# Hybrid decoder: convolution, spatial gating unit and two routed mixture-of-experts layers

A Trainium2 kernel in raw Bass, and a series of changes to it. Each change is traced through the code, then its result is given.

The large weights stream as numbered units of [128, 1024]: SP loads them in pairs into a ring of six slots during the convolution and eight after it. For each unit ACT copies `raw` to `hi` and posts `hi_ready`; DVE or Pool, as the table `POOL` says, writes `lo` and posts `lo_ready` or `lo_ready_p`; PE multiplies in three passes and posts `unit_used`, which frees the slot's `hi` and `lo`; the split into `lo` frees its `raw`. In each of the two expert layers ACT, DVE and PE normalise and route 512 tokens, and then run 16 experts of 112 slots, with optional overflow turns for heavier loads. Pool gathers token rows for each expert and scatters the results into `acc[layer]`. Every order between engines and DMAs comes from semaphore counts, many of them computed from the lists `LO_DVE`, `LO_POOL` and `INDEX`.

## The inputs

The reference program's inputs, by name, type and shape:

~~~text
x: float32 [1, 512, 1024]
a_w_in: float32 [1, 1024, 3072]
a_conv_w: float32 [1, 3, 1024]
a_w_out: float32 [1, 1024, 1024]
b_w_in: float32 [1, 1024, 4096]
b_ln_g: float32 [1, 2048]
b_ln_b: float32 [1, 2048]
b_ws: float32 [1, 8, 128, 128]
b_bs: float32 [1, 8, 128]
b_w_out: float32 [1, 2048, 1024]
router_w: float32 [1024, 16]
router_bias: float32 [16]
moe_w_gate: float32 [2, 16, 1024, 512]
moe_w_up: float32 [2, 16, 1024, 512]
moe_w_down: float32 [2, 16, 512, 1024]
ln_mix_g: float32 [2, 1024]
ln_mix_b: float32 [2, 1024]
ln_ffn_g: float32 [2, 1024]
ln_ffn_b: float32 [2, 1024]
~~~

## The kernel

This version passes the check below. Parts that the changes do not touch are left out, as marked.

~~~python
import concourse.bass as bass
from concourse import mybir
from contextlib import ExitStack
F32 = mybir.dt.float32
F32R = mybir.dt.float32r
BF16 = mybir.dt.bfloat16
I32 = mybir.dt.int32
ALU = mybir.AluOpType
ACT = mybir.ActivationFunctionType
AX = mybir.AxisListType
P = 128
D = 1024
S = 512
NT = S // P
KD = D // P
BANK = 512
E = 16
T = 112
TILES = -(-S // T)
G = 4
F = 512
KF = F // P
SGU = 2048
NC = SGU // P
H = 8
ALPHA = 4.0 ** 0.25
EPS = 1e-5
KB = 1024
UN = 1024
RING = 8
N_CONV = 3 * KD
CRING = 6
OUT0 = N_CONV
GU, DN = KD, KF
EU = GU + DN
MOE = [OUT0 + KD, 0]
# ... lines 37 to 40 left out
UNITS = MOE[1] + E * EU
def gu0(layer, e):
    return MOE[layer] + (0 if e == 0 else GU + EU * (e - 1))
def dn0(layer, e):
    return MOE[layer] + (GU + EU * e + GU if e < E - 1 else GU + EU * e)
def slot_of(n):
    return n % CRING if n < N_CONV else (n + CRING - N_CONV % RING) % RING
def before(n):
    back = CRING if n < N_CONV else RING
    m = n - back
    return m if m >= 0 and slot_of(m) == slot_of(n) else None
def pool_owned():
    own = [False] * UNITS
    for layer in (0, 1):
        for k in range(GU - 1):
            own[gu0(layer, 0) + k] = True
        for e in range(1, E):
            own[gu0(layer, e) + 3] = True
        for e in range(E):
            own[dn0(layer, e) + 3] = True
    return own
POOL = pool_owned()
LO_DVE = [sum(not x for x in POOL[:n + 1]) for n in range(UNITS)]
LO_POOL = [sum(POOL[:n + 1]) for n in range(UNITS)]
INDEX = list(range(UNITS))
def pair_count():
    seen, out = [0] * (RING // 2), []
# ... lines 68 to 71 left out
PAIRS = pair_count()
# ... lines 73 to 76 left out
class Chain:
# ... lines 78 to 82 left out
    def sync(self):
        self.eng.wait_ge(self.sem, self.n if isinstance(self.i, int) else self.i * self.per + self.n)
    def step(self, ins):
        self.post(ins)
        self.sync()
    def enter(self, i, per):
        self.i, self.per, self.start = i, per, self.n
# ... lines 90 to 96 left out
def hybrid_decoder(nc, x, x_t, w_dense0, w_moe, w_dense1, conv_w, router_w, router_bias,
                   w_s, b_s, v_gain, v_bias, ln_par, out):
    ctx = ExitStack()
    with ctx:
# ... lines 101 to 118 left out
        X = place("X", [P, NT, D], F32, 80 * KB)
# ... lines 120 to 127 left out
        U = place("U", [P, NC, S], F32, 32 * KB)
        V = place("V", [P, NC, NT, P], F32, 64 * KB)
# ... lines 130 to 188 left out
        def scratch(layer):
            at_ = 70 * KB if layer == 0 else wcT_at - zone
            out = {}
            for name, shape, dt in (
                    ("sig", [E, P], F32),
                    ("biased", [P, E], F32),
                    ("beats", [P, G, G, 2, G], F32),
                    ("rank", [P, E], F32),
                    ("top2", [P, E], F32),
                    ("gsc", [P, G], F32),
                    ("gbeats", [P, G, 2, G], F32),
                    ("grank", [P, G], F32),
                    ("most_f", [P, 1], F32),
                    ("by_slot", [P, E, 6], F32),
                    ("gsum", [P, NT], F32),
                    ("gates", [P, NT, E], F32),
                    ("place_", [P, NT, E], F32)):
                size = 4
                for d in shape[1:]:
                    size *= d
                if name == "by_slot" and layer == 0:
                    at_ = 60 * KB
                tensor = nc.alloc_sbuf_tensor_at(f"{name}{layer}", shape, dt, offset=zone + at_)
                at_ += -(-size // 32) * 32
                out[name] = tensor
            return out
        scr = [scratch(0), scratch(1)]
        ps = ctx.enter_context(nc.psum_tensor("ps", [P, 8, BANK], F32))
        x_rows = nc.dram_tensor("x_rows", [S, D], F32)
        x_mid = nc.dram_tensor("x_mid", [S, D], F32)
        acc = [nc.dram_tensor(f"acc{l}", [S + P, D], F32) for l in (0, 1)]
        def sem(name):
            return ctx.enter_context(nc.semaphore(name))
        raw_in = [sem(f"raw_in{s}") for s in range(RING // 2)]
# ... lines 223 to 307 left out
        def split_hi(act, n, step=0, i=0):
            s = slot_of(n)
            if n % 2 == 0:
                act.wait_ge(raw_in[s // 2], at(PAIRS, n, step, i) * 16)
            if before(n) is not None:
                act.wait_ge(unit_used, at(INDEX, before(n), step, i) + 1)
            nc.scalar.activation(hi[:, s, :], raw[:, s, :], ACT.Copy).then_inc(hi_ready, 1)
        def split_lo(eng, n, step=0, i=0, count=None):
            s = slot_of(n)
            eng.wait_ge(hi_ready, at(INDEX, n, step, i) + 1 if count is None else count)
            eng.tensor_tensor(lo[:, s, :], raw[:, s, :], hi[:, s, :], ALU.subtract) \
               .then_inc(lo_ready_p if POOL[n] else lo_ready, 1)
        def passes(out_, a_hi, a_lo, b_hi, b_lo, first, last):
            nc.tensor.matmul(out_, a_hi, b_hi, start=first, stop=False)
            nc.tensor.matmul(out_, a_hi, b_lo, start=False, stop=False)
            return nc.tensor.matmul(out_, a_lo, b_hi, start=False, stop=last)
        TRB = (2, 0)
        LGB = (4, 2)
        IDB = (5, 3)
        TR_MIX, TR_FFN = (0, 4 * NT), 2 * NT
# ... lines 328 to 368 left out
        EP = EU // 2
# ... lines 370 to 372 left out
        def overflow_pool(pool, layer, spare):
            o, load = over[layer], heavy(pool, layer)
            chain = Chain(pool, o.pool)
            def expert(turn, e):
                q = e + E * (turn - 1)
                src = idx[:, e:e + 1] if isinstance(e, int) else idx[:, bass.ds(e, 1)]
                chain.step(nc.gpsimd.tensor_copy(idx_col[:, 0:1], src))
                used = q * EP
                if not isinstance(e, int):
                    pool.reg_mov(spare, used)
                    used = spare
                pool.wait_ge(xrow_out[0], 16 * (layer + 1))
                gather(pool, 0, 0).then_inc(o.xg, 16)
                for k in range(EP):
                    if k >= 2:
                        pool.wait_ge(o.used, q * EP + (k - 1))
                    elif not is_zero(q):
                        pool.wait_ge(o.used, used)
                    pool.dma_start(w_over[:, k % 2, :], w_moe[layer, e, k, :, :]).then_inc(o.w[k % 2], 16)
                pool.wait_ge(o.yo, q + 1)
                over_ = (q + 1) * 16
                if not isinstance(e, int):
                    pool.reg_mov(spare, over_)
                    over_ = spare
                pool.wait_ge(y_out, 16 * E * (layer + 1))
                scatter(pool, layer, y_over[0:T, :], idx_col[0:T, 0:1]).then_inc(o.out, 16)
                pool.wait_ge(o.out, over_)
            for turn in range(1, TILES):
                with pool.If(load > T * turn):
                    pool.wait_ge(xgT_ready, E * (layer + 1))
                    pool.wait_ge(o.idx, turn)
                    expert(turn, 0)
                    with pool.Fori(0, E - 1) as i:
                        chain.enter(i, 1)
                        expert(turn, i + 1)
                    chain.leave(E - 1)
        def overflow_dve(dve, layer):
            o, load = over[layer], heavy(dve, layer)
            chain = Chain(dve, o.dve)
            for turn in range(1, TILES):
                q0 = E * (turn - 1)
                with dve.If(load > T * turn):
                    dve.wait_ge(hT_lo_ready, E * (layer + 1))
                    dve.wait_ge(gates_done, layer + 1)
                    chain.step(nc.vector.tensor_scalar(scr[layer]["place_"][:, :, :], posm[:, :, :], float(T * turn), None,
                                                       ALU.subtract))
                    for t in range(NT):
                        if t:
                            dve.wait_ge(o.ids, NT * (turn - 1) + t)
# ... lines 422 to 434 left out
        def overflow_act(act, layer):
            o, load = over[layer], heavy(act, layer)
            def expert(turn, e):
                q = e + E * (turn - 1)
                act.wait_ge(o.tr, q + 1)
                nc.scalar.activation(x_over[:, :, 0:T], slots(ps[:, 5:7, :]), ACT.Copy).then_inc(o.xo, 1)
                act.wait_ge(o.used, q * EP + GU // 2)
                nc.scalar.activation(sgate[0:T, :], ps[0:T, 0, :], ACT.Silu).then_inc(o.silu, 1)
                act.wait_ge(o.hT, q + 1)
                nc.scalar.activation(h_over[:, :, 0:T], slots(ps[:, 4:5, :]), ACT.Copy).then_inc(o.hTo, 1)
                act.wait_ge(o.used, q * EP + EP)
                if not is_zero(q):
                    act.wait_ge(o.out, q * 16)
                weight = slot_gate[0:T, e:e + 1] if isinstance(e, int) else slot_gate[0:T, bass.ds(e, 1)]
                nc.scalar.activation(y_over[0:T, :], ps[0:T, 2:4, :].rearrange("p b n -> p (b n)"), ACT.Copy,
                                     scale=weight).then_inc(o.yo, 1)
            for turn in range(1, TILES):
                with act.If(load > T * turn):
                    expert(turn, 0)
                    with act.Fori(0, E - 1) as i:
                        expert(turn, i + 1)
                    act.wait_ge(o.out, 16 * E * turn)
# ... lines 457 to 499 left out
        def _(sp):
# ... lines 501 to 504 left out
            def load_pair(n, src, step=0, i=0):
                s = slot_of(n)
                if before(n) is not None:
                    m = before(n)
                    if POOL[m] != POOL[m + 1]:
                        first = lo_count(sp, m, step, i, counts[0])
                        second = lo_count(sp, m + 1, step, i, counts[1])
                        sp.wait_ge(lo_sem(m), first)
                        sp.wait_ge(lo_sem(m + 1), second)
                    else:
# ... lines 515 to 527 left out
            def experts(layer):
                def expert_pair(c, i, k):
                    e = plus(c, i)
                    return w_moe[layer, e if isinstance(e, int) else sp.snap(e), k, :, :]
                def turn(e, i=0):
                    step = 0 if isinstance(i, int) else 2 * EU
                    for k in range(GU // 2):
                        load_pair(gu0(layer, e + 1) + 2 * k, expert_pair(e + 1, i, k), step, i)
                    for k in range(DN // 2):
                        load_pair(dn0(layer, e) + 2 * k, expert_pair(e, i, GU // 2 + k), step, i)
                for k in range(GU // 2):
                    load_pair(gu0(layer, 0) + 2 * k, w_moe[layer, 0, k, :, :])
                turn(0)
                turn(1)
                with sp.Fori(0, 6) as i:
                    turn(2, i)
                    turn(3, i)
                turn(14)
                for k in range(DN // 2):
                    load_pair(dn0(layer, E - 1) + 2 * k, w_moe[layer, E - 1, GU // 2 + k, :, :])
# ... lines 548 to 555 left out
        def _(pool):
# ... lines 557 to 583 left out
            def fetch(layer, c, i=0, later=None):
# ... lines 585 to 590 left out
                if later is not None:
                    pool.reg_mov(spare, later)
                pool.wait_ge(xrow_out[0], 16 * (layer + 1))
                gather(pool, b, b).then_inc(xg_in[b], 16)
            def add_out(layer, c, i=0, later=None):
# ... lines 596 to 601 left out
                if later is not None:
                    pool.reg_mov(spare, later)
                pool.wait_ge(acc_out, 16 * (NT + 1) * (layer + 1))
                scatter(pool, layer, y[0:T, c % 2, :], out_col[0:T, :]).then_inc(y_out, 16)
            def experts(layer):
                for k in range(GU):
                    if POOL[gu0(layer, 0) + k]:
                        split_lo(pool, gu0(layer, 0) + k)
                for t in range(NT):
                    pool.wait_ge(xrow_out[t], 16 * (layer + 1))
                pool.wait_ge(idx_ready, layer + 1)
                for e in range(3):
                    fetch(layer, e)
                def turn(e, i=0):
                    g, d = gu0(layer, e + 1) + 3, dn0(layer, e) + 3
                    if isinstance(i, int):
                        if e + 3 < E:
                            fetch(layer, e + 3)
                        split_lo(pool, g)
                        if e:
                            add_out(layer, e - 1)
                        split_lo(pool, d)
                    else:
                        fetch(layer, e + 3, i, later=at(INDEX, g, 2 * EU, i) + 1)
                        split_lo(pool, g, 2 * EU, i, count=spare)
                        add_out(layer, e - 1, i, later=at(INDEX, d, 2 * EU, i) + 1)
                        split_lo(pool, d, 2 * EU, i, count=spare)
                turn(0)
                with pool.Fori(0, 6) as i:
                    chain.enter(i, 4)
                    turn(1, i)
                    turn(2, i)
                chain.leave(6)
                turn(13)
                turn(14)
                split_lo(pool, dn0(layer, E - 1) + 3)
                add_out(layer, E - 2)
                add_out(layer, E - 1)
# ... lines 640 to 646 left out
        def _(act):
# ... lines 648 to 650 left out
            def preload(func):
                preloads.step(nc.scalar.activation(warm[:, :], eps[:, :], func))
# ... lines 653 to 667 left out
            copy(ws_sum[:, :, :].rearrange("p h i -> p (h i)"),
                 ps[:, 2:4, :].rearrange("p b n -> p (b n)")).then_inc(ws_copied, 1)
            def conv_tile(c, i, ahead):
                j = plus(c, i)
                for n in ahead[:-1]:
                    split_hi(act, n, CRING, i)
                act.wait_ge(unit_used, plus(3 * c + 3, i, 6))
                if c:
                    act.wait_ge(bz_ready, j)
# ... lines 677 to 686 left out
            conv_tile(7, 0, (29, 30, 31))
            def params(layer, which, dst):
                for k in range(2):
                    act.dma_start(dst[:, k, :], ln_par[layer, which, k, :].partition_broadcast(P)).then_inc(par_in, 16)
            def root(q, t):
                act.wait_ge(var_ready, q + 1)
                nc.scalar.activation(std[:, t:t + 1], mv[:, t, 1:2], ACT.Sqrt, bias=eps[:, :]).then_inc(std_ready, 1)
            def router_in(layer, t):
                act.wait_ge(normed, 8 * layer + t + 1)
                act.dma_start(x_rows[t * P:(t + 1) * P, :], X[:, t, :]).then_inc(xrow_out[t], 16)
                for h in range(2):
                    act.wait_ge(tr_ready, TR_MIX[layer] + 2 * t + h + 1)
                    if h == 0 and t:
                        act.wait_ge(logit_ready, NT * layer + t)
                    copy(xTt[layer][:, 4 * h:4 * h + 4, :],
                         ps[:, TRB[layer] + h, :].rearrange("p (k s) -> p k s", k=4)).then_inc(tr_taken, 1)
            def scores(layer, t):
                if t < NT - 1:
                    preload(ACT.Sigmoid)
                act.wait_ge(logit_ready, NT * layer + t + 1)
                nc.scalar.activation(scr[layer]["sig"][:, :], ps[0:E, TRB[layer], 0:P], ACT.Sigmoid).then_inc(sig_ready, 1)
            def residual(layer, t):
                act.wait_ge(xrow_out[t], 16 * (layer + 1))
                act.wait_ge(normed, 8 * layer + t + 1)
                preloads.step(nc.scalar.activation(X[:, t, :], X[:, t, :], ACT.Copy, scale=ALPHA))
                act.dma_start(acc[layer][t * P:(t + 1) * P, :], X[:, t, :]).then_inc(acc_out, 16)
                if t == 0:
                    act.dma_start(acc[layer][S:S + P, :], X[:, t, :]).then_inc(acc_out, 16)
            def norm_and_route(layer):
                def ahead(first, n):
                    for k in range(first, first + n):
                        split_hi(act, gu0(layer, 0) + k)
                preload(ACT.Sqrt)
                root(8 * layer, 0)
                router_in(layer, 0)
                scores(layer, 0)
                preload(ACT.Sqrt)
                root(8 * layer + 1, 1)
                router_in(layer, 1)
                preload(ACT.Sqrt)
                root(8 * layer + 2, 2)
                scores(layer, 1)
                residual(layer, 0)
                router_in(layer, 2)
                residual(layer, 1)
                ahead(0, 2)
                scores(layer, 2)
                preload(ACT.Sqrt)
                ahead(2, 1)
                root(8 * layer + 3, 3)
                ahead(3, 2)
                router_in(layer, 3)
                preload(ACT.Sigmoid)
                residual(layer, 2)
                scores(layer, 3)
                ahead(5, 3)
            def experts(layer):
                m0 = E * layer
                def x_hi(c, i=0):
                    act.wait_ge(xgT_ready, plus(c + m0 + 1, i))
                    copy(xgT_hi[:, :, 0:T], slots(ps[:, 5:7, :])).then_inc(xgT_hi_ready, 1)
                def silu(c, step=0, i=0):
                    act.wait_ge(unit_used, at(INDEX, gu0(layer, c) + GU - 1, step, i) + 1)
                    if c + m0:
                        act.wait_ge(hid_ready, plus(c + m0, i))
                    nc.scalar.activation(sgate[0:T, :], ps[0:T, 0, :], ACT.Silu).then_inc(silu_ready, 1)
                def h_hi(c, i=0):
                    act.wait_ge(hT_ready, plus(c + m0 + 1, i))
                    copy(hT_hi[:, :, 0:T], slots(ps[:, 4:5, :])).then_inc(hT_hi_ready, 1)
                def y_copy(c, step=0, i=0):
                    act.wait_ge(unit_used, at(INDEX, dn0(layer, c) + DN - 1, step, i) + 1)
                    e, n = plus(c, i), plus(c + m0 - 1, i)
                    if c + m0 >= 2:
# ... lines 760 to 763 left out
                    nc.scalar.activation(y[0:T, c % 2, :], ps[0:T, 2:4, :].rearrange("p b n -> p (b n)"), ACT.Copy,
                                         scale=weight).then_inc(y_copied, 1)
                def turn(e, i=0, more_x=True):
                    step = 0 if isinstance(i, int) else 2 * EU
                    n0 = gu0(layer, e + 1) + GU
                    for k in range(GU - 1):
                        split_hi(act, n0 + k, step, i)
                    silu(e + 1, step, i)
                    if more_x:
                        x_hi(e + 2, i)
                    for k in range(GU - 1, EU):
                        if n0 + k < UNITS:
                            split_hi(act, n0 + k, step, i)
                    y_copy(e, step, i)
                    h_hi(e + 1, i)
                preload(ACT.Silu)
                x_hi(0)
                residual(layer, 3)
                params(layer, 1, ffn_par)
                for k in range(GU - 1):
                    split_hi(act, gu0(layer, 1) + k)
                silu(0)
                x_hi(1)
                split_hi(act, gu0(layer, 1) + GU - 1)
                h_hi(0)
                turn(0)
                turn(1)
                with act.Fori(0, 6) as i:
                    turn(2, i)
                    turn(3, i)
                turn(14, more_x=False)
# ... lines 795 to 798 left out
            def finish(layer, t):
                act.wait_ge(normed, 8 * layer + 4 + t + 1)
                if layer == 1:
                    act.dma_start(out[t * P:(t + 1) * P, :], X[:, t, :]).then_inc(out_done, 16)
# ... lines 803 to 807 left out
                         ps[:, TRB[0] + h, :].rearrange("p (k s) -> p k s", k=4)).then_inc(xt_hi, 1)
            def combine(layer):
                act.wait_ge(acc_out, 16 * (NT + 1) * (layer + 1))
                act.wait_ge(y_out, 16 * E * (layer + 1))
                for t in range(NT):
                    act.dma_start(X[:, t, :], acc[layer][t * P:(t + 1) * P, :]).then_inc(acc_in[t], 16)
                preload(ACT.Sqrt)
                for t in range(NT):
                    root(8 * layer + 4 + t, t)
                    finish(layer, t)
            params(0, 0, mix_par[0])
            norm_and_route(0)
            experts(0)
            overflow_act(act, 0)
            combine(0)
            nc.scalar.activation(warm[:, :], eps[:, :], ACT.Gelu).then_inc(u_copied, 1)
            with act.Fori(0, 2) as i:
                for a in range(8):
                    act.wait_ge(unit_used, plus(U0 + a + 1, i, 8))
                    nc.scalar.activation(tile_of(U, plus(a, i, 8)), ps[:, a % 2, :], ACT.Gelu).then_inc(u_copied, 1)
                    split_hi(act, U0 + 8 + a, RING, i)
            act.wait_ge(xmid_out, 16 * NT)
            for nb in range(4):
                for t in range(NT):
                    if t < NT - 1:
                        act.wait_ge(v_ready, (NT - 1) * nb + t + 1)
                    else:
                        act.wait_ge(unit_used, V0 + 4 * nb + 4)
                    nc.scalar.activation(V[:, 4 * nb:4 * nb + 4, t, :],
                                         ps[:, (nb % 2) * 4 + t, :].rearrange("p (j c) -> p j c", j=4),
# ... lines 838 to 844 left out
            for t in (2, 3):
                nc.scalar.activation(V[:, :, t, :], V[:, :, t, :], ACT.Identity, scale=rstd[:, t:t + 1],
                                     bias=nmr[:, t:t + 1]).then_inc(v_normed_a, 1)
            for j in range(NC):
                act.wait_ge(g_ready, j + 1)
                copy(gated(j)[0], U[:, j, :]).then_inc(g_hi_ready, 1)
                if j >= 3 and j % 2:
                    split_hi(act, SO0 + 8 + (j - 3) // 2)
            act.dma_start(X[:, :, :], x_mid.ap().rearrange("(t p) d -> p t d", p=P)).then_inc(x_back, 16)
            act.wait_ge(g_lo_ready, NC)
            params(1, 0, mix_par[1])
            split_hi(act, SO0 + 15)
            norm_and_route(1)
            experts(1)
            overflow_act(act, 1)
            combine(1)
            act.wait_ge(out_done, 16 * NT)
        @block.vector
        def _(dve):
            chain = Chain(dve, dve_step)
            def own_lo(n, step=0, i=0):
                if not POOL[n]:
                    split_lo(dve, n, step, i)
            for c in range(4):
                dve.wait_ge(xt_hi, c + 1)
                nc.vector.tensor_tensor(xT_lo[:, 2 * c:2 * c + 2, :], xT_raw[:, 2 * c:2 * c + 2, :],
# ... lines 871 to 877 left out
            dve.wait_ge(xt_lo, 4)
            def conv_tile(c, i, ahead):
                j = plus(c, i)
                for n in ahead[:-1]:
# ... lines 882 to 906 left out
            def norm(q, t, par, n_par):
# ... lines 908 to 917 left out
                nc.vector.scalar_tensor_tensor(out=X[:, t, :], in0=X[:, t, :], scalar=rstd[:, t:t + 1],
                                               in1=par[:, 1, :], op0=ALU.mult, op1=ALU.add).then_inc(normed, 1)
            def mix_norm(layer, t):
                if t < NT - 1:
                    dve.wait_ge(mix_ready, (NT - 1) * layer + t + 1)
                else:
                    dve.wait_ge(unit_used, gu0(layer, 0))
                if layer == 0:
                    dve.wait_ge(x_in, 16)
# ... lines 927 to 934 left out
            def route(layer, t):
                dve.wait_ge(s_ready, NT * layer + t + 1)
                src = ps[:, LGB[layer], P:P + E]
                chain.post(nc.vector.tensor_copy(score[:, t, :], src))
                chain.step(nc.vector.tensor_tensor(scr[layer]["biased"][:, :], src, rbias[:, :], ALU.add))
                by_g = scr[layer]["biased"][:, :].rearrange("p (g i) -> p g i", g=G)
                other = by_g[:, :, None, :].to_broadcast([P, G, G, G])
                mine = by_g[:, :, :, None].to_broadcast([P, G, G, G])
                chain.post(nc.vector.tensor_tensor(scr[layer]["beats"][:, :, :, 0, :], other, mine, ALU.is_gt))
                chain.step(nc.vector.tensor_tensor(scr[layer]["beats"][:, :, :, 1, :], other, mine, ALU.is_equal))
                chain.step(nc.vector.tensor_tensor(scr[layer]["beats"][:, :, :, 1, :], scr[layer]["beats"][:, :, :, 1, :],
                                                   earlier[:, None, :, :].to_broadcast([P, G, G, G]), ALU.mult))
                chain.step(nc.vector.reduce_sum(scr[layer]["rank"][:, :], scr[layer]["beats"][:, :, :, :, :].rearrange("p g i a j -> p (g i) (a j)"),
                                                axis=AX.X))
                chain.step(nc.vector.scalar_tensor_tensor(out=scr[layer]["top2"][:, :], in0=scr[layer]["rank"][:, :], scalar=2.0, in1=scr[layer]["biased"][:, :],
                                                          op0=ALU.is_lt, op1=ALU.mult))
                chain.step(nc.vector.reduce_sum(scr[layer]["gsc"][:, :], scr[layer]["top2"][:, :].rearrange("p (g i) -> p g i", g=G), axis=AX.X))
                other = scr[layer]["gsc"][:, None, :].to_broadcast([P, G, G])
                mine = scr[layer]["gsc"][:, :, None].to_broadcast([P, G, G])
                chain.post(nc.vector.tensor_tensor(scr[layer]["gbeats"][:, :, 0, :], other, mine, ALU.is_gt))
                chain.step(nc.vector.tensor_tensor(scr[layer]["gbeats"][:, :, 1, :], other, mine, ALU.is_equal))
                chain.step(nc.vector.tensor_tensor(scr[layer]["gbeats"][:, :, 1, :], scr[layer]["gbeats"][:, :, 1, :], earlier[:, :, :], ALU.mult))
                chain.step(nc.vector.reduce_sum(scr[layer]["grank"][:, :], scr[layer]["gbeats"][:, :, :, :].rearrange("p i a j -> p i (a j)"), axis=AX.X))
                chain.step(nc.vector.scalar_tensor_tensor(out=order[:, t, :].rearrange("p (g i) -> p g i", g=G),
                                                          in0=scr[layer]["grank"][:, :, None].to_broadcast([P, G, G]), scalar=4.0,
                                                          in1=scr[layer]["rank"][:, :].rearrange("p (g i) -> p g i", g=G),
                                                          op0=ALU.mult, op1=ALU.add))
                nc.vector.tensor_scalar(sel[:, t, :], order[:, t, :], 2.0, None, ALU.is_lt).then_inc(sel_ready, 1)
                dve.wait_ge(pos_ready, NT * layer + t + 1)
                chain.step(nc.vector.tensor_tensor(posm[:, t, :], sel[:, t, :], ps[:, LGB[layer], 160:160 + E], ALU.mult))
                slots_hot(dve, hot[layer][t], posm, t).then_inc(hot_ready, 1)
            def route_ids(layer):
                dve.wait_ge(ids_ready, NT * layer + NT)
                chain.step(nc.vector.tensor_copy(scr[layer]["by_slot"][:, :, 0:3],
                                                 ps[:, IDB[layer], 0:3 * E].rearrange("p (e a) -> p e a", a=3)))
                rows_by_slot(chain, layer).then_inc(idx_ready, 1)
# ... lines 971 to 984 left out
            def slot_gates(layer):
                dve.wait_ge(gates_by_slot, layer + 1)
                chain.step(nc.vector.tensor_copy(scr[layer]["by_slot"][:, :, 3:6],
                                                 ps[:, 7, 0:3 * E].rearrange("p (e a) -> p e a", a=3)))
                gates_of_slots(chain, layer).then_inc(slot_gate_ready, 1)
            def norm_and_route(layer):
                mix_norm(layer, 0)
                for t in range(1, NT):
                    mix_norm(layer, t)
                    route(layer, t - 1)
                route(layer, NT - 1)
                route_ids(layer)
                own_lo(gu0(layer, 0) + GU - 1)
            def experts(layer):
                m0 = E * layer
                def x_lo(c, i=0):
                    dve.wait_ge(xgT_hi_ready, plus(c + m0 + 1, i))
                    nc.vector.tensor_tensor(xgT_lo[:, :, 0:T], slots(ps[:, 5:7, :]), xgT_hi[:, :, 0:T], ALU.subtract) \
                             .then_inc(xgT_lo_ready, 1)
                def hidden(c, i=0):
                    dve.wait_ge(silu_ready, plus(c + m0 + 1, i))
                    if c + m0:
                        dve.wait_ge(hT_ready, plus(c + m0, i))
                    nc.vector.tensor_tensor(hid[0:T, :], sgate[0:T, :], ps[0:T, 1, :], ALU.mult).then_inc(hid_ready, 1)
                def h_lo(c, i=0):
                    dve.wait_ge(hT_hi_ready, plus(c + m0 + 1, i))
                    nc.vector.tensor_tensor(hT_lo[:, :, 0:T], slots(ps[:, 4:5, :]), hT_hi[:, :, 0:T], ALU.subtract) \
                             .then_inc(hT_lo_ready, 1)
                def turn(e, i=0, more_x=True):
                    step = 0 if isinstance(i, int) else 2 * EU
                    n0 = gu0(layer, e + 1) + GU
                    for k in range(GU - 1):
                        own_lo(n0 + k, step, i)
                    hidden(e + 1, i)
                    if more_x:
                        x_lo(e + 2, i)
                    for k in range(GU - 1, EU):
                        if n0 + k < UNITS:
                            own_lo(n0 + k, step, i)
                    h_lo(e + 1, i)
                x_lo(0)
                route_gates(layer)
                for k in range(GU - 1):
                    own_lo(gu0(layer, 1) + k)
                hidden(0)
                slot_gates(layer)
                x_lo(1)
                own_lo(gu0(layer, 1) + GU - 1)
                h_lo(0)
                turn(0)
                turn(1)
                with dve.Fori(0, 6) as i:
                    turn(2, i)
                    turn(3, i)
                turn(14, more_x=False)
                if layer == 0:
                    for k in range(4):
                        own_lo(U0 + 4 + k)
            def combine(layer):
                def x_lo(t):
                    for h in range(2):
                        dve.wait_ge(xt_hi, 4 + 2 * t + h + 1)
                        dst = slice(4 * h, 4 * h + 4), slice(t * P, (t + 1) * P)
                        nc.vector.tensor_tensor(xT_lo[:, dst[0], dst[1]],
                                                ps[:, TRB[0] + h, :].rearrange("p (k s) -> p k s", k=4),
                                                xT_hi[:, dst[0], dst[1]], ALU.subtract).then_inc(xt_lo, 1)
                for t in range(NT):
                    dve.wait_ge(acc_in[t], 16 * (layer + 1))
                    norm(8 * layer + 4 + t, t, ffn_par, 2 + 2 * layer)
                    if layer == 0 and t:
                        x_lo(t - 1)
                if layer == 0:
                    x_lo(NT - 1)
# ... lines 1058 to 1081 left out
            for t in (0, 1):
                nc.vector.tensor_scalar(V[:, :, t, :], V[:, :, t, :], mv[:, t, 0:1], rstd[:, t:t + 1],
                                        ALU.subtract, ALU.mult).then_inc(v_normed, 1)
            for k in range(4):
                own_lo(V0 + 20 + k)
            dve.wait_ge(bs_in, 16)
            dve.wait_ge(ws_copied, 2)
            def g_lo(j):
                dve.wait_ge(g_hi_ready, j + 1)
                nc.vector.tensor_tensor(gated(j)[1], U[:, j, :], gated(j)[0], ALU.subtract).then_inc(g_lo_ready, 1)
            for j in range(NC):
                h = j // 2
# ... lines 1094 to 1110 left out
            dve.wait_ge(x_back, 16)
            dve.wait_ge(unit_used, SO0 + 8)
            for t in range(NT):
                nc.vector.scalar_tensor_tensor(out=X[:, t, 0:BANK], in0=X[:, t, 0:BANK], scalar=ALPHA, in1=ps[:, t, :],
# ... lines 1115 to 1121 left out
        def _(pe):
# ... lines 1123 to 1133 left out
            def conv_tile(c, i=0):
# ... lines 1135 to 1137 left out
                for g in range(3):
# ... lines 1139 to 1141 left out
                    for k in range(KD):
# ... lines 1143 to 1145 left out
                        ins = passes(ps[:, 3 * (c % 2) + g, :], hi[:, s, w], lo[:, s, w], xT_hi[:, k, :], xT_lo[:, k, :],
                                     k == 0, k == KD - 1)
                    ins.then_inc(unit_used, 1)
            conv_tile(0)
            conv_tile(1)
# ... lines 1151 to 1153 left out
            def mix(layer, t, between):
# ... lines 1155 to 1159 left out
                for m, (k, h, n) in enumerate(steps):
# ... lines 1161 to 1181 left out
                    if t == NT - 1 and last_of_unit:
                        ins.then_inc(unit_used, 1)
                    elif t < NT - 1 and m == len(steps) - 1:
                        ins.then_inc(mix_ready, 1)
# ... lines 1186 to 1188 left out
            def turn_tile(q, t, bank):
                pe.wait_ge(normed, q + 1)
                for h in range(2):
                    for k in range(4):
# ... lines 1193 to 1210 left out
            def ids(layer, t):
                pe.wait_ge(hot_ready, NT * layer + t + 1)
                sum_by_slot(hot[layer][t], IDB[layer], t, 0, 3).then_inc(ids_ready, 1)
            def sum_by_slot(onehot, bank, t, first, n):
                for e in range(E):
                    ins = nc.tensor.matmul(ps[0:T, bank, n * e:n * (e + 1)], onehot[:, e, :],
# ... lines 1217 to 1224 left out
            def mix_and_route(layer):
                T = lambda t: lambda: turn_tile(8 * layer + t, t, TRB[layer])
                L = lambda t: lambda: logits(layer, t)
                B = lambda t: lambda: by_token(layer, t)
                C = lambda t: lambda: positions(layer, t)
                I = lambda t: lambda: ids(layer, t)
# ... lines 1231 to 1240 left out
            def experts(layer):
                m0 = E * layer
                def turn_x(c, i=0):
                    pe.wait_ge(xg_in[c % 2], plus(16 * ((c + m0) // 2 + 1), i, 16))
                    if c + m0:
                        pe.wait_ge(xgT_lo_ready, plus(c + m0, i))
                    for k in range(KD):
                        ins = nc.tensor.transpose(ps[:, 5 + k // 4, (k % 4) * P:(k % 4) * P + T],
                                                  xg[0:T, c % 2, k * P:(k + 1) * P], ident[0:T, 0:T])
                    ins.then_inc(xgT_ready, 1)
                def gate_up(c, step=0, i=0):
# ... lines 1252 to 1254 left out
                    for k in range(GU):
# ... lines 1256 to 1258 left out
                        for h in range(2):
                            cols = slice(h * F, (h + 1) * F)
                            ins = passes(ps[0:T, h, :], xgT_hi[:, k, 0:T], xgT_lo[:, k, 0:T], hi[:, s, cols], lo[:, s, cols],
                                         k == 0, k == GU - 1)
                        ins.then_inc(unit_used, 1)
                def turn_h(c, i=0):
                    pe.wait_ge(hid_ready, plus(c + m0 + 1, i))
                    if c + m0:
                        pe.wait_ge(hT_lo_ready, plus(c + m0, i))
                    for k in range(KF):
                        ins = nc.tensor.transpose(ps[:, 4, k * P:k * P + T], hid[0:T, k * P:(k + 1) * P],
                                                  ident[0:T, 0:T])
                    ins.then_inc(hT_ready, 1)
                def down(c, step=0, i=0):
# ... lines 1273 to 1275 left out
                    for k in range(DN):
# ... lines 1277 to 1279 left out
                        for h in range(2):
                            cols = slice(h * BANK, (h + 1) * BANK)
                            ins = passes(ps[0:T, 2 + h, :], hT_hi[:, k, 0:T], hT_lo[:, k, 0:T], hi[:, s, cols], lo[:, s, cols],
                                         k == 0, k == DN - 1)
                        ins.then_inc(unit_used, 1)
                def turn(e, i=0, more_x=True):
                    step = 0 if isinstance(i, int) else 2 * EU
                    gate_up(e + 1, step, i)
                    if more_x:
                        turn_x(e + 2, i)
                    down(e, step, i)
                    turn_h(e + 1, i)
                turn_x(0)
                gate_up(0)
                turn_x(1)
                gates_to_slots(layer)
                turn_h(0)
                turn(0)
                turn(1)
                with pe.Fori(0, 6) as i:
                    turn(2, i)
                    turn(3, i)
                turn(14, more_x=False)
                down(15)
            mix_and_route(0)
            experts(0)
            overflow_pe(pe, 0, sum_by_slot)
            for t in range(NT):
                if t:
# ... lines 1309 to 1311 left out
            with pe.Fori(0, 2) as i:
                for a in range(8):
# ... lines 1314 to 1319 left out
                    for k in range(KD):
                        w = slice(k * P, (k + 1) * P)
                        ins = passes(ps[:, a % 2, :], hi[:, s, w], lo[:, s, w], xT_hi[:, k, :], xT_lo[:, k, :],
                                     k == 0, k == KD - 1)
                    ins.then_inc(unit_used, 1)
            pe.wait_ge(u_copied, NC + 1)
            for nb in range(4):
                for m in range(4):
                    n, s = V0 + 4 * nb + m, slot_of(V0 + 4 * nb + m)
                    wait_lo(pe, n)
                    for kk in range(2):
                        k = 2 * m + kk
                        for t in range(NT):
# ... lines 1333 to 1335 left out
                            ins = passes(ps[:, (nb % 2) * 4 + t, :], xT_hi[:, k, tok], xT_lo[:, k, tok],
                                         hi[:, s, cols], lo[:, s, cols], k == 0, k == KD - 1)
                            if k == KD - 1 and t < NT - 1:
                                ins.then_inc(v_ready, 1)
                    ins.then_inc(unit_used, 1)
            def spatial(j):
                if j >= 2:
                    pe.wait_ge(sg_taken, j - 1)
                for t in range(NT):
                    ins = nc.tensor.matmul(ps[:, 4 + j % 2, t * P:(t + 1) * P], V[:, j, t, :], wcT[:, j // 2, :],
                                           start=True, stop=True)
                ins.then_inc(sg_ready, 1)
            pe.wait_ge(v_normed, 2)
            pe.wait_ge(v_normed_a, 2)
            for j in range(4):
                spatial(j)
            for m in range(8):
                n, s = SO0 + m, slot_of(SO0 + m)
                pe.wait_ge(g_lo_ready, 2 * m + 2)
                wait_lo(pe, n)
                for kk in range(2):
                    k = 2 * m + kk
                    for t in range(NT):
                        tok, cols = slice(t * P, (t + 1) * P), slice(kk * BANK, (kk + 1) * BANK)
                        a_hi, a_lo = (part[:, tok] for part in gated(k))
                        ins = passes(ps[:, t, :], a_hi, a_lo, hi[:, s, cols], lo[:, s, cols], k == 0, k == NC - 1)
                ins.then_inc(unit_used, 1)
                for j in (2 * m + 4, 2 * m + 5):
                    if j < NC:
                        spatial(j)
            pe.wait_ge(sg_taken, NC)
            mix_and_route(1)
            experts(1)
            overflow_pe(pe, 1, sum_by_slot)
def _pairs(units):
    n = units.shape[0] // 2
    return units.reshape(n, 2, P, UN).transpose(0, 2, 1, 3).reshape(n, P, 2 * UN)
def kernel(**inputs):
    import numpy as np
    from concourse import bacc
    from concourse.bass_utils import run_bass_kernel_spmd
    a = {k: np.asarray(v) for k, v in inputs.items()}
# ... lines 1378 to 1406 left out
    for name, v in data.items():
        v = np.ascontiguousarray(v)
        arrays["in_" + name] = v
        args.append(nc.dram_tensor("in_" + name, v.shape, mybir.dt.from_np(v.dtype), kind="ExternalInput").ap())
    out = nc.dram_tensor("out", [S, D], F32, kind="ExternalOutput").ap()
# ... lines 1412 to 1415 left out
~~~

## The check

Each version is built for the chip and then run in the instruction-level simulator with its race detector on. The run must end, and the outputs must be finite and agree with the reference within bounds. A version can fail by a data race (a PSUM bank conflict among them), a semaphore race, a deadlock, NaN or inf, wrong values, a read of memory that it has not written, or a refusal by the build. The simulator fills memory that was never written with NaN and refuses most reads of bytes that still belong to an earlier tile.

## Change 1, to the kernel above

~~~diff
--- before.py
+++ after.py
@@ -52,7 +52,7 @@
 def pool_owned():
     own = [False] * UNITS
     for layer in (0, 1):
-        for k in range(GU - 1):
+        for k in (1, 3, 5, 7):
             own[gu0(layer, 0) + k] = True
         for e in range(1, E):
             own[gu0(layer, e) + 3] = True
@@ -705,14 +705,14 @@
                     preload(ACT.Sigmoid)
                 act.wait_ge(logit_ready, NT * layer + t + 1)
                 nc.scalar.activation(scr[layer]["sig"][:, :], ps[0:E, TRB[layer], 0:P], ACT.Sigmoid).then_inc(sig_ready, 1)
-            def residual(layer, t):
-                act.wait_ge(xrow_out[t], 16 * (layer + 1))
-                act.wait_ge(normed, 8 * layer + t + 1)
-                preloads.step(nc.scalar.activation(X[:, t, :], X[:, t, :], ACT.Copy, scale=ALPHA))
-                act.dma_start(acc[layer][t * P:(t + 1) * P, :], X[:, t, :]).then_inc(acc_out, 16)
-                if t == 0:
-                    act.dma_start(acc[layer][S:S + P, :], X[:, t, :]).then_inc(acc_out, 16)
             def norm_and_route(layer):
+                def residual(t):
+                    act.wait_ge(xrow_out[t], 16 * (layer + 1))
+                    act.wait_ge(normed, 8 * layer + t + 1)
+                    preloads.step(nc.scalar.activation(X[:, t, :], X[:, t, :], ACT.Copy, scale=ALPHA))
+                    act.dma_start(acc[layer][t * P:(t + 1) * P, :], X[:, t, :]).then_inc(acc_out, 16)
+                    if t == 0:
+                        act.dma_start(acc[layer][S:S + P, :], X[:, t, :]).then_inc(acc_out, 16)
                 def ahead(first, n):
                     for k in range(first, first + n):
                         split_hi(act, gu0(layer, 0) + k)
@@ -726,20 +726,20 @@
                 preload(ACT.Sqrt)
                 root(8 * layer + 2, 2)
                 scores(layer, 1)
-                residual(layer, 0)
+                residual(0)
                 router_in(layer, 2)
-                residual(layer, 1)
-                ahead(0, 2)
                 scores(layer, 2)
                 preload(ACT.Sqrt)
-                ahead(2, 1)
                 root(8 * layer + 3, 3)
-                ahead(3, 2)
+                ahead(0, 2)
                 router_in(layer, 3)
                 preload(ACT.Sigmoid)
-                residual(layer, 2)
+                ahead(2, 1)
                 scores(layer, 3)
-                ahead(5, 3)
+                residual(1)
+                ahead(3, GU - 3)
+                residual(2)
+                residual(3)
             def experts(layer):
                 m0 = E * layer
                 def x_hi(c, i=0):
@@ -778,8 +778,6 @@
                     h_hi(e + 1, i)
                 preload(ACT.Silu)
                 x_hi(0)
-                residual(layer, 3)
-                params(layer, 1, ffn_par)
                 for k in range(GU - 1):
                     split_hi(act, gu0(layer, 1) + k)
                 silu(0)
@@ -817,6 +815,7 @@
                     finish(layer, t)
             params(0, 0, mix_par[0])
             norm_and_route(0)
+            params(0, 1, ffn_par)
             experts(0)
             overflow_act(act, 0)
             combine(0)
@@ -855,6 +854,7 @@
             params(1, 0, mix_par[1])
             split_hi(act, SO0 + 15)
             norm_and_route(1)
+            params(1, 1, ffn_par)
             experts(1)
             overflow_act(act, 1)
             combine(1)
@@ -994,7 +994,6 @@
                     route(layer, t - 1)
                 route(layer, NT - 1)
                 route_ids(layer)
-                own_lo(gu0(layer, 0) + GU - 1)
             def experts(layer):
                 m0 = E * layer
                 def x_lo(c, i=0):
@@ -1022,7 +1021,12 @@
                         if n0 + k < UNITS:
                             own_lo(n0 + k, step, i)
                     h_lo(e + 1, i)
+                first = gu0(layer, 0)
+                own_lo(first)
+                own_lo(first + 2)
                 x_lo(0)
+                own_lo(first + 4)
+                own_lo(first + 6)
                 route_gates(layer)
                 for k in range(GU - 1):
                     own_lo(gu0(layer, 1) + k)
@@ -1292,8 +1296,8 @@
                 turn_x(0)
                 gate_up(0)
                 turn_x(1)
+                turn_h(0)
                 gates_to_slots(layer)
-                turn_h(0)
                 turn(0)
                 turn(1)
                 with pe.Fori(0, 6) as i:
~~~

The change alternates the first expert's `split_lo` units between Pool and DVE, and reorders `residual`, `params`, `ahead`, `own_lo` and `turn_h(0)` on their engines. Two things are to be checked: whether `lo_ready` and `lo_ready_p` reach the counts `load_pair` and `gate_up(0)` wait for with no cycle through `hi_ready`, and whether `turn_h(0)` ahead of `gates_to_slots` agrees with DVE's order of `hidden(0)`, `slot_gates` and `h_lo(0)`.

`POOL` is true for units 1, 3, 5 and 7 of the first expert, which Pool's loop splits; `own_lo(first)`, `own_lo(first + 2)`, `own_lo(first + 4)` and `own_lo(first + 6)` take the rest. In layer 0 these are units 32 to 39, so `lo_ready` goes from 32 to `LO_DVE[38]` = 36 and `lo_ready_p` from 0 to `LO_POOL[39]` = 4. `load_pair` for unit 40 finds owners of 32 and 33 unequal and waits for both counts. ACT's eight `split_hi` wait for SP's loads and for the `mix` units eight earlier. DVE's `x_lo(0)`, between units 34 and 36, needs `turn_x(0)`, which PE issues before `gate_up(0)`. That needs Pool's first gather, behind Pool's four splits and `idx_ready`; ACT posts the eight `hi_ready` ahead of `x_hi(0)`, and DVE posts `idx_ready` ahead of unit 32. Each count is reached without a circle.

`turn_h(0)` waits for `hid_ready` 1, or 17 in layer 1. DVE posts it in `hidden(0)`, ahead of `slot_gates(layer)`, which waits for `gates_by_slot`. PE therefore passes `turn_h(0)` and goes on to `gates_to_slots(layer)`. `h_lo(0)` comes last on DVE, behind `x_lo(1)`, whose `turn_x(1)` precedes `turn_h(0)` on PE. The transposes write bank 4 and `slot_gates` reads bank 7, so both orders agree. Each `residual(t)` still follows `router_in(layer, t)`, which waits for tile t's transposes, and the four `params` calls keep their order.

Verdict: it passes the check.

Result: the version passed the check.

## Change 2, on top of change 1

~~~diff
--- before.py
+++ after.py
@@ -52,7 +52,7 @@
 def pool_owned():
     own = [False] * UNITS
     for layer in (0, 1):
-        for k in (1, 3, 5, 7):
+        for k in range(GU - 1):
             own[gu0(layer, 0) + k] = True
         for e in range(1, E):
             own[gu0(layer, e) + 3] = True
~~~

The change marks the first expert's units 0 to 6 as Pool-owned in each layer, in place of units 1, 3, 5 and 7, and leaves every `own_lo` call where it is. Two things are to be checked: whether each of the eight units from `gu0(layer, 0)` gets exactly one `split_lo`, and whether `lo_ready` and `lo_ready_p` advance in step with `LO_DVE` and `LO_POOL`.

Pool's loop tests `if POOL[gu0(layer, 0) + k]` and now splits units 0 to 6. On DVE, `own_lo` acts only `if not POOL[n]`, so the calls for `first`, `first + 2`, `first + 4` and `first + 6` emit nothing. Unit 7 is DVE's, and no call names it. In layer 0 that is unit 39: its `lo` is never written, and `gate_up(0)` multiplies what the slot held before.

`LO_DVE` still counts it: `LO_DVE[39]` = 33. The split of unit 40 brings `lo_ready` to 33, so layer 0 moves on one split late. Layer 0 has 7 + 15 + 16 = 38 Pool units, so `LO_DVE[271]` = 272 - 38 = 234, and DVE has posted 233.

DVE's next split is unit 280 in `experts(1)`, behind `mix_norm(1, 0)`, which waits for `mix_ready` 4. PE posts that at the end of `mix` for t = 0, which needs unit 271 and so `lo_ready` 234. PE waits for DVE and DVE for PE. The stale `lo` is a second fault, but outputs are compared only after a run that ends.

Verdict: it deadlocks.

Result: the version deadlocked.

~~~text
DeadlockException: Deadlock detected!
simulate(): machine quiescent with 52 timeline(s) still parked — deadlock:
  core 0 I-1334: parked on SemWait { wait: SyncWait { sync_type: semaphore, id: 104, ant_name: Some("hi_ready"), wait_mode: sem_ge_imm, wait_value: Some(273), wait_reg: None }, receive_overhead_ns: 35 }
  core 0 I-1336: parked on DeviceAcquire { device: Engine { engine: Pool, component: WAIT_STAGE }, role: OTHER, parts: DeviceParts { mask: 65535, mode: 0 } }
  core 0 I-1338: parked on DeviceAcquire { device: Engine { engine: Pool, component: WAIT_STAGE }, role: OTHER, parts: DeviceParts { mask: 65535, mode: 0 } }
  core 0 I-1340: parked on DeviceAcquire { device: Engine { engine: Pool, component: WAIT_STAGE }, role: OTHER, parts: DeviceParts { mask: 65535, mode: 0 } }
[cut]
~~~

## Change 3, on top of change 1

~~~diff
--- before.py
+++ after.py
@@ -854,7 +854,6 @@
             params(1, 0, mix_par[1])
             split_hi(act, SO0 + 15)
             norm_and_route(1)
-            params(1, 1, ffn_par)
             experts(1)
             overflow_act(act, 1)
             combine(1)
@@ -994,6 +993,7 @@
                     route(layer, t - 1)
                 route(layer, NT - 1)
                 route_ids(layer)
+                own_lo(gu0(layer, 0) + GU - 1)
             def experts(layer):
                 m0 = E * layer
                 def x_lo(c, i=0):
~~~

The change removes ACT's `params(1, 1, ffn_par)` and adds `own_lo(gu0(layer, 0) + GU - 1)` at the end of DVE's `norm_and_route`. Two things are to be checked: whether `par_in` and `ffn_par` hold the count and the layer-1 values that `norm` in `combine(1)` needs, and whether the added `own_lo` leaves that unit split once, by the engine `POOL` names.

`params` issues two DMAs, each with `.then_inc(par_in, 16)`, so one call adds 32. Three calls remain: `params(0, 0, mix_par[0])`, `params(0, 1, ffn_par)` and `params(1, 0, mix_par[1])`, 96 in all. In `combine(1)` DVE calls `norm(8 * layer + 4 + t, t, ffn_par, 2 + 2 * layer)`, whose last argument, `n_par`, is 4: it waits for the fourth parameter load, 4 * 32 = 128. No later line adds to `par_in`, and `ffn_par` does not hold layer 1's values.

`norm` for tile 0 therefore never reaches its final `scalar_tensor_tensor`, the one with `.then_inc(normed, 1)`. Three finished groups of four tiles leave `normed` at 12. ACT's `finish(1, 0)` waits for 8 + 4 + 0 + 1 = 13 before it stores `out`. DVE waits for a DMA that ACT does not issue, and ACT waits for DVE.

The added `own_lo(gu0(layer, 0) + GU - 1)` names unit 7, for which `POOL` is true, so it emits nothing. Pool's loop splits that unit once. The second place holds, and the missing load stops the kernel.

Verdict: it deadlocks.

Result: the version deadlocked.

~~~text
DeadlockException: Deadlock detected!
simulate(): machine quiescent with 6 timeline(s) still parked — deadlock:
  The program has branches, so an instruction said to be still to come may never run.
  Core 0: DVE is stuck at I-5533 (TensorScalarPtr, kernel.py:913): par_in (Sem115) is 96 and must be >= 128. Everything found on this core that adds to it has run; ACT I-3094 (DMACopy, kernel.py:690) is the last in program order.
  Core 0: PL is stuck at I-10740 (EventSemaphore): barrier_Pool_Activation_PE_DVE_SP_gather (Sem96) is 2 and must be >= 4. ACT I-10731 (Drain, just after kernel.py:800) would add 1, but comes 8 instructions after I-3743, where ACT is stuck; 1 more instruction would add to it.
[cut]
~~~
